# A change to a kernel

A Trainium2 kernel in raw Bass. Each change is traced through the code before it is run; then its result is given, and at the end why.

## The inputs

From the reference program:

~~~python
D_MODEL = 1024
BATCH = 1
SEQ = 256
DEPTH = 1
PLE_DIM = 256
EPS = 1e-6
ROPE_THETA = 10000.0
MOBA_HEADS = 8
MOBA_HEAD_DIM = 64
MOBA_BLOCK = 256
MOBA_TOPK = 3
MOBA_Q_CHUNK = 16
MOBA_WIDTH = MOBA_HEADS * MOBA_HEAD_DIM
MLA_HEADS = 8
MLA_Q_LORA = 256
MLA_KV_LORA = 128
MLA_NOPE_DIM = 64
MLA_ROPE_DIM = 32
MLA_V_DIM = 64
MLA_QK_DIM = MLA_NOPE_DIM + MLA_ROPE_DIM
MLA_WIDTH = MLA_HEADS * MLA_V_DIM
MLA_Q_BLOCK = 128
N_EXPERTS = 32
TOP_K = 4
D_EXPERT = 1024
SWIGLU_LIMIT = 7.0
SWIGLU_ALPHA = 1.702
EXPERT_ROW_BLOCK = 128
IN_SPLITS = (MOBA_WIDTH, MOBA_WIDTH, MOBA_WIDTH, MLA_Q_LORA, MLA_KV_LORA, MLA_ROPE_DIM, D_MODEL, D_MODEL)
D_IN = 3 * MOBA_WIDTH + MLA_Q_LORA + MLA_KV_LORA + MLA_ROPE_DIM + 2 * D_MODEL
DEPTH_2 = 2
CONV_WIDTH = D_MODEL // 2
CONV_HEADS = 8
CONV_K = 3
POOL_WIDTH = D_MODEL // 2
POOL_WINDOWS = (2, 4, 8, 16)
POOL_GROUPS = len(POOL_WINDOWS)
POOL_GROUP_DIM = POOL_WIDTH // POOL_GROUPS
MIX_WIDTH = CONV_WIDTH + POOL_WIDTH
def setup_inputs(seed=0):
    out = dict(first_inputs(seed))
    for name, value in second_inputs(seed + 1).items():
        if name != "x":
            out[name + "_2"] = value
    return out
def setup_inputs(seed=0):
    import zlib
    import numpy as np
    out = dict(_drawn_inputs(seed))
    spreads = {}
    factors = {'moba_q_norm': 3.107,
     'moba_k_norm': 3.696,
     'mla_q_lat_norm': 6.933,
     'mla_kv_lat_norm': 4.156,
     'mla_q_norm': 2.918,
     'mla_k_norm': 4.051,
     'b_gate_up': 7.992,
     'b_down': 8.0,
     'g_ple': 39.664,
     'b_ada_2': 3.136,
     'g_post_2': 4.135}
    for name, (base, spread) in spreads.items():
        noise = np.random.default_rng([zlib.crc32(name.encode()), seed]).standard_normal(out[name].shape)
        drawn = base * np.exp(spread * noise) if base else spread * noise
        out[name] = __import__('jax').numpy.asarray(drawn.astype(out[name].dtype))
    for name, factor in factors.items():
        out[name] = (out[name] * factor).astype(out[name].dtype)
    return out
~~~

## The kernel

This version passes the check below. Parts that the changes do not touch are left out, as marked.

~~~python
import numpy as np
import concourse.bass as bass
from concourse import mybir
from contextlib import ExitStack
P = 128
S, D = 256, 1024
HALVES = S // P
KC = D // P
HEADS, HD = 8, 64
QL, KVL, ROPE, QK = 256, 128, 32, 96
NOPE, VD = 64, 64
E, TOPK, F = 32, 4, 1024
CAP = 64
ROUNDS = S // CAP
PCOLS = ROUNDS * E
# ... lines 16 to 20 left out
NORMS = 9
FFN_NORM = 7
NEG = -1e30
# ... lines 24 to 30 stand in the diff
SLOTS3 = 8
HIGHS = 6
C_ID, C_BEFORE, C_ONES, C_SLOT = 0, P, 2 * P, 3 * P
# ... lines 34 to 40 left out
C_MHALF = C_THR + ROUNDS
# ... lines 42 to 48 left out
def shape_constants():
# ... lines 50 to 57 left out
    def rope(dim):
        half = dim // 2
        inv = np.float32(THETA) ** (-(np.arange(half, dtype=np.float32) / np.float32(half)))
        ang = np.arange(S, dtype=np.float32)[:, None] * inv[None, :].astype(np.float32)
# ... lines 62 to 66 left out
    for k in range(P):
        c[k, C_SEL + k % E:C_SEL + PCOLS:E] = 1.0
# ... lines 69 to 71 left out
    c[:, C_THR:C_THR + ROUNDS] = (np.arange(ROUNDS) + 1) * CAP
    c[:, C_MHALF] = -0.5
    inv = np.stack([1.0 / np.minimum(np.arange(1, S + 1), w) for w in POOL_WINDOWS]).astype(np.float32)
    return c, np.ascontiguousarray(np.broadcast_to(inv.reshape(1, -1), (P, 4 * S)))
def build(nc, t, out):
# ... lines 77 to 80 left out
    V, G, A, T = nc.vector, nc.gpsimd, nc.scalar, nc.tensor
    ds = bass.ds
    ctx = ExitStack()
    with ctx:
# ... lines 85 to 91 left out
        def sem(name):
            return ctx.enter_context(nc.semaphore(name))
        ring = sb("ring", [P, SLOTS, SLOT])
        X = sb("X", [P, HALVES, D])
        HN = sb("HN", [P, HALVES, D])
        HT = sb("HT", [P, KC, S])
        const = sb("const", [P, NCONST])
        arena = sb("arena", [P, 72 * 256])
        w_low = rounded("w_low", "ring", [P, SLOTS3, SLOT])
        ring_highs = rounded("ring_highs", "ring", [P, SLOTS - SLOTS3, SLOT], SLOTS3 * SLOT)
        arena_highs = rounded("arena_highs", "arena", [P, 4, SLOT])
        tok_low = rounded("tok_low", "HN", [P, HALVES, KC, P])
        tok_high = rounded("tok_high", "arena", [P, HALVES, KC, P], 48 * 256)
        bias = rounded("bias", "arena", [P, 3 * 512], 26 * 256)
        esel = rounded("esel", "arena", [P, 3, P], 23 * 256)
        pick = rounded("pick", "arena", [P, HALVES, 2, CAP], 22 * 256)
        HT_r, HN_r = rounded("HT_r", "HT", [P, KC, S]), rounded("HN_r", "HN", [P, KC, S])
        tabs = sb("tabs", [P, 4 * HALVES * HD + 4 * HALVES * ROPE])
        gains = sb("gains", [P, 2 * HD + 2 * QK + E])
# ... lines 111 to 113 left out
        wr = sb("wr", [P, KC, E])
        posm = sb("posm", [P, HALVES, PCOLS + 2])
        gain8 = sb("gain8", [P, KC])
        wtok = sb("wtok", [P, HALVES, PCOLS])
        st = sb("st", [P, 128])
        cwide = sb("cwide", [P, KC, 2 * ADA_COLS - 1])
        nextra = sb("nextra", [P, 1], i32)
        top_i = sb("top_i", [P, HALVES, 8], u32)
        ps = ctx.enter_context(nc.psum_tensor("ps", [P, 8, 512], fp32))
        def view(kb, n, pattern=None, **kw):
            a = arena[:, kb * 256:kb * 256 + n]
            return a.rearrange(pattern, **kw) if pattern else a
        ident = const[:, C_ID:C_ID + P]
        before = const[:, C_BEFORE:C_BEFORE + P]
        ones = const[:, C_ONES:C_ONES + P]
# ... lines 129 to 136 stand in the diff
        kTb = view(16, HEADS * S, "p (a b) -> p a b", a=HEADS)
        latT = [view(70, S), view(71, S), view(60, S)]
        mT = view(8, KC * S, "p (a b) -> p a b", a=KC)
        moba = [view(24 + 4 * i, HALVES * 512, "p (a b) -> p a b", a=HALVES) for i in range(3)]
        qTa = hn_flat[:, 0:D].rearrange("p (a b) -> p a b", a=4)
        kTa = hn_flat[:, D:2 * D].rearrange("p (a b) -> p a b", a=4)
        qm = view(36, HALVES * HEADS * QK, "p (a b) -> p a b", a=HALVES)
        km = view(42, HALVES * HEADS * QK, "p (a b) -> p a b", a=HALVES)
        wuq = view(48, 2 * 768, "p (a b) -> p a b", a=2)
        kv = view(48, HALVES * D, "p (a b) -> p a b", a=HALVES)
        merged = kv
        SQ = view(56, HALVES * 768)
        vec_rows = view(56, 2 * P, "p (a b) -> p a b", a=2)
        SW = view(62, 1024)
# ... lines 151 to 165 stand in the diff
        W3 = PAD + S
        U = view(32, 4 * W3, "p (a b) -> p a b", a=4)
        WA = arena[:, 36 * 256 + 64:36 * 256 + 64 + 4 * W3].rearrange("p (a b) -> p a b", a=4)
        WB = arena[:, 40 * 256 + 128:40 * 256 + 128 + 4 * W3].rearrange("p (a b) -> p a b", a=4)
        diag, conv = WB[:, :, PAD:W3], WA[:, :, PAD:W3]
        PL, SG, T1, UA = [view(45 + 4 * i, D) for i in range(4)]
# ... lines 172 to 179 stand in the diff
        mtab = [[tabs[:, (2 * i + j) * TM:(2 * i + j + 1) * TM] for j in range(2)] for i in range(2)]
        o = 4 * TM
        LT = HALVES * ROPE
        ltab = []
        for i in range(2):
            ltab.append([tabs[:, o + j * LT:o + (j + 1) * LT] for j in range(2)])
# ... lines 186 to 188 left out
        b_rt = gains[:, 2 * HD + 2 * QK:2 * HD + 2 * QK + E]
# ... lines 190 to 192 left out
        s_full s_free scored prob_done t_full t_free pv_done y_done
        gates_open merged_done half_out x_half wr_gained ffn_sums fT_high fT_low rt_full lg_ready mask_done expd pos_full
        tok_highs tok_lows routed
        ada_out ada_in chunk_used1 chunk_used2 chunk_used3
        bias_high bias_ready pick_ready pickw_ready esel0_ready esel1_ready xg_ready gather_done gu_used
        g_ready mid_ready sig_ready hid_ready scatT_done scat_ready hidT_full hidT_ready
        y_ready sc_ready sc_used
        pads_set ple_sums ple_sig x_cols x_ready
        l_sums l_hn l_pooled l_gp_sig l_ga_sig l_conv l_diag l_ysum l_tmp l_step
# ... lines 202 to 208 stand in the diff
        fullL, movedL = [sem(f"fullL_{p}") for p in range(4)], [sem(f"movedL_{p}") for p in range(4)]
        FIRST = 1
        def ordinals(uses):
# ... lines 212 to 217 left out
        N = None
# ... lines 219 to 221 left out
        order1 += [("A0", 0), ("B0", 0)] + [("ada1", i) for i in range(4)] + [("A1", 0), ("B1", 0)]
        order1 += [("ada1", i) for i in range(4, 8)] + [(name, kh) for name in ("o0", "o1") for kh in range(2)]
        order1 += [("ada1", i) for i in range(8, 2 * ADA_COLS)]
        at1 = {c: n for n, c in enumerate(order1)}
        def used1(name):
            return 1 + max(n for c, n in at1.items() if c[0] == name)
        U1, _, _ = ordinals([("vec", 2, N), ("hT0", 0, N), ("hT1", 1, N), ("q", 2, used1("q")), ("k", 0, used1("k")),
                             ("lat", 1, used1("lat")), ("v", 2, used1("v")), ("qTa", 0, N), ("kTa", 1, N),
                             ("latT", 2, N), ("qm0", 0, N), ("qm1", 1, N), ("kv0", 2, N), ("kv1", 0, N),
                             ("ga0", 2, used1("ga0")), ("ga1", 2, used1("ga1")),
                             ("qTb0", 2, N), ("qTb1", 0, N), ("kTb0", 1, N), ("mod0", 0, N), ("kTb1", 2, N),
# ... lines 233 to 242 stand in the diff
            p, fills, _, chunks = U1[name]
            if chunks:
                eng.wait_ge(s["chunk_used1"], chunks)
            else:
                eng.wait_ge(full1[p], fills + 1)
            return p
        def moved(eng, name):
            eng.wait_ge(moved1[U1[name][0]], U1[name][2] + 1)
            return U1[name][0]
        def free(pe, name):
            if U1[name][2]:
                pe.wait_ge(moved1[U1[name][0]], U1[name][2])
            return U1[name][0]
        def filled3(eng, name):
            p, fills, _, chunks = U3[name]
            if chunks:
                eng.wait_ge(s["chunk_used3"], chunks)
            else:
                eng.wait_ge(full3[p], fills + 1)
            return p
        def moved3_(eng, name):
            eng.wait_ge(moved3[U3[name][0]], U3[name][2] + 1)
            return U3[name][0]
# ... lines 266 to 276 left out
        RT_BANK, POS_BANK = 2 * U1["fT0"][0], 2 * U1["fT0"][0] + 1
# ... lines 278 to 281 left out
        def cols(a, i, l=None):
            return a[:, i:i + 1] if l is None else a[:, ds(l + i, 1)]
# ... lines 284 to 318 left out
        def slot3(n, tile=ring):
            return tile[:, n % SLOTS3, :]
        def high_of(m):
# ... lines 322 to 327 stand in the diff
            return ring[:, i % SLOTS, 0:a * b].rearrange("p (a b) -> p a b", a=a)
        gu_v = t["w_gate_up"].rearrange("a e (p q k) n -> (a e) q p k n", q=4, k=2)
        dn_v = t["w_down"].rearrange("a e (f p j) n -> (a e) f p j n", f=2, j=4)
        block = ctx.enter_context(nc.Block())
        @block.sync
        def _(sp):
            sp.dma_start(X[:], t["x"][0].rearrange("(h p) n -> p h n", p=P)).then_inc(s["x_in"], 16)
            sp.dma_start(const[:], t["consts"]).then_inc(s["const_in"], 16)
            sp.wait_ge(s["x_in"], 16)
            sp.wait_ge(s["vec_in"], 16 * 11)
            def ada_moved(l):
                sp.wait_ge(s["ada_out"], 4 * (l + 1))
                for r in range(4):
                    for c in range(4):
                        sp.dma_start(ada_mods[l][ADA_COLS * c:ADA_COLS * c + ADA_COLS, r, :],
                                     ada_rows[l][32 * r:32 * r + ADA_COLS, c * P:c * P + P]).then_inc(s["ada_in"], 16)
            for n, (src, a, b) in enumerate(chunks1):
                if n == used1("ada0") + SLOTS1 + 1:
                    ada_moved(0)
# ... lines 347 to 380 stand in the diff
            for h in range(HALVES):
                sp.wait_ge(s["x_ready"], 2 * LAYERS + h + 1)
                sp.dma_start(out[0, h * P:h * P + P, :], X[:, h, :]).then_inc(s["out_stored"], 16)
            sp.wait_ge(s["out_stored"], 16 * HALVES)
        @block.gpsimd
        def _(pool):
            G.memset(cwide[:], 0.0).then_inc(s["cwide_zero"], 1)
# ... lines 388 to 395 left out
            def table(dst, cos, sin, g, w):
                G.tensor_tensor(hv(dst[0]), hv(cos), b2(g, w), ALU.mult)
                h = w // 2
                G.tensor_tensor(hv(dst[1])[:, :, 0:h], hv(sin)[:, :, 0:h], b2(g[:, h:w], h), ALU.mult)
                return G.tensor_tensor(hv(dst[1])[:, :, h:w], hv(sin)[:, :, h:w], b2(g[:, 0:h], h), ALU.mult)
# ... lines 401 to 406 left out
            def power(w0, n):
                powers[0] += 1
                pool.wait_ge(s["pow_in"], powers[0])
                G.tensor_tensor(st[:, w0:w0 + n], st[:, w0:w0 + n],
                                const[:, C_MHALF:C_MHALF + 1].to_broadcast([P, n]),
                                ALU.pow).then_inc(s["pow_out"], 1)
            power(0, 2)
            power(16, 16)
            power(32, 16)
# ... lines 416 to 422 stand in the diff
                    rows = raw_bias[r0:r0 + E, :]
                    pool.dma_start(rows[:, 0:1024].rearrange("p (u n) -> p u n", u=2), gate_up[:, :, g, :]
                                   ).then_inc(s["bias_in"], 16)
                    pool.dma_start(rows[:, 1024:1536], t["b_down"][0, :, g * 512:g * 512 + 512]
                                   ).then_inc(s["bias_in"], 16)
            power(0, 1)
# ... lines 429 to 441 stand in the diff
                power(0, 2)
                power(0, 2)
        @block.scalar
        def _(act):
# ... lines 446 to 456 left out
            act.dma_start(gain8[:], t["g_ffn"][0].rearrange("(p k) -> p k", k=KC)).then_inc(s["gain_in"], 16)
            for src, i, r in rows:
                act.dma_start(vec_rows[r:r + src.shape[0], i, :], src).then_inc(s["vec_in"], 16)
            for dst, src in ((g_mq, t["moba_q_norm"]), (g_mk, t["moba_k_norm"]), (g_lq, t["mla_q_norm"]),
                             (g_lk, t["mla_k_norm"]), (b_rt, t["b_router"])):
                act.dma_start(dst, src[0].partition_broadcast(P)).then_inc(s["gain_in"], 16)
# ... lines 463 to 468 left out
            p = filled(act, "vec")
            A.copy(colA[:], ps[:, 2 * p, 0:NA])
            A.copy(colB[:], ps[:, 2 * p + 1, 0:NB]).then_inc(moved1[p], 1)
            act.wait_ge(moved1[p], 1)
            A.activation(st[:, 100:108], colB[:, B_C:B_C + KC], ACT.Sigmoid).then_inc(s["c_sigmoid"], 1)
            def scaled(p, done, dst, n, gain):
                for i in range(n):
                    last = A.activation(dst(i), flat(p, S, i * S), ACT.Copy, scale=gain(i))
                last.then_inc(done[p], 1)
            for j in range(2):
                scaled(filled(act, f"hT{j}"), moved1, lambda i: HT[:, 4 * j + i, :], 4,
                       lambda i: cols(colA, A_MIX + 4 * j + i))
            def move(name, dst, src):
                p = filled(act, name)
                A.copy(dst, src(p)).then_inc(moved1[p], 1)
# ... lines 484 to 489 left out
            scaled(filled(act, "latT"), moved1, lambda i: latT[i], 3, lambda i: cols(colA, A_LAT + i))
            act.wait_ge(s["pow_out"], 4)
            for h in range(HALVES):
                p = filled(act, f"qm{h}")
                A.activation(qm[:, h, :], flat(p, 768), ACT.Copy, scale=st[:, h:h + 1]).then_inc(moved1[p], 1)
            for h in range(HALVES):
                p = filled(act, f"kv{h}")
                A.activation(kv[:, h, :], flat(p), ACT.Copy, scale=st[:, 2 + h:3 + h]).then_inc(moved1[p], 1)
            def ada_out(l):
                act.wait_ge(s["chunk_used1"], used1(f"ada{l}"))
                for r in range(0, P, 32):
                    A.copy(ada_rows[l][r:r + ADA_COLS, :], ps[r:r + ADA_COLS, ADA_BANK, :]).then_inc(s["ada_out"], 1)
# ... lines 502 to 525 left out
            A.copy(bias[:], raw_bias).then_inc(s["bias_high"], 1)
            for h in range(HALVES):
# ... lines 528 to 536 left out
                A.activation(ex[:, h, :], lg[:, h, :], ACT.Exp, bias=st[:, 4 + h:5 + h]).then_inc(s["expd"], 1)
            ada_out(1)
            act.wait_ge(s["routed"], 1)
            extra = act.value_load(nextra[0:1, 0:1], min_val=0, max_val=ROUNDS - 1)
            with act.Fori(0, extra * PAIRS + PAIRS) as i:
                for e in range(2):
                    act.wait_ge(s["g_ready"], i * 2 + (e + 1))
                    A.activation(sig, glu, ACT.Sigmoid, scale=ALPHA).then_inc(s["sig_ready"], 1)
# ... lines 545 to 550 left out
                    A.copy(hidT, ps[:, 4, :]).then_inc(s["hidT_ready"], 1)
                    act.wait_ge(s["chunk_used2"], i * (2 * GROUPS) + (e * GROUPS + GROUPS))
# ... lines 553 to 556 left out
            def w_split(m):
# ... lines 558 to 561 left out
                A.copy(high_of(m), slot3(n)).then_inc(s["w_highs"], 1)
# ... lines 563 to 570 left out
            act.wait_ge(s["chunk_used2"], extra * (E * GROUPS) + E * GROUPS)
# ... lines 572 to 574 left out
            A.copy(pT, flat(p, 512).rearrange("p (a b) -> p a b", a=2)).then_inc(moved3[p], 1)
# ... lines 576 to 593 left out
            for l in range(LAYERS):
# ... lines 595 to 606 left out
                act.wait_ge(s["pads_set"], 4)
                A.copy(U[:, :, PAD:W3], flat(p).rearrange("p (a b) -> p a b", a=4)).then_inc(movedL[p], 1)
# ... lines 609 to 636 left out
        def _(dve):
# ... lines 638 to 661 left out
            def mod_columns(l, p, done, n):
                m = mods[:, l, :]
                V.tensor_tensor(m, ps[:, 2 * p, 0:24], colB[:, B_ADA + 24 * l:B_ADA + 24 * l + 24],
                                ALU.add).then_inc(done[p], 1)
                dve.wait_ge(done[p], n)
                run(V.scalar_tensor_tensor(m[:, 8:16], m[:, 8:16], 1.0, colA[:, A_PRE + 8 * l:A_PRE + 8 * l + 8],
                                           ALU.add, ALU.mult))
                run(V.tensor_tensor(m[:, 16:24], m[:, 16:24], colA[:, A_POST + 8 * l:A_POST + 8 * l + 8], ALU.mult))
                join()
# ... lines 671 to 724 left out
            def mla_step(i):
# ... lines 726 to 731 left out
                elif i % 3 == 1:
# ... lines 733 to 759 left out
            def normalise(br):
# ... lines 761 to 764 left out
                V.tensor_tensor(HN[:, br, :].rearrange("p (a d) -> p a d", d=HD),
                                flat(3).rearrange("p (a d) -> p a d", d=HD),
                                r.unsqueeze(2).to_broadcast([P, 16, HD]), ALU.mult).then_inc(s["y_done"], 1)
            for h0 in (0, HEADS):
                if h0:
                    mod_columns(0, filled(dve, "mod0"), moved1, U1["mod0"][2] + 1)
                for h in range(h0, h0 + HEADS + 1):
                    if h < h0 + HEADS:
                        score(h)
                    if h > h0:
                        out_of_t(h - 1)
                    if h0 == 0 and h < 6:
# ... lines 777 to 783 stand in the diff
                V.tensor_tensor(merged[:, :, part], gate[0][:, :, part], pair(p), ALU.mult).then_inc(moved1[p], 1)
                moved(dve, f"A{g}")
                p = filled(dve, f"B{g}")
                V.tensor_tensor(tmp, gate[1][:, :, part], pair(p), ALU.mult).then_inc(moved1[p], 1)
                moved(dve, f"B{g}")
                V.tensor_tensor(merged[:, :, part], merged[:, :, part], tmp, ALU.add).then_inc(s["merged_done"], 1)
                dve.wait_ge(s["merged_done"], g + 1)
            def x_sum(h):
                p, q = U1["o0"][0], U1["o1"][0]
                if h == 0:
                    dve.wait_ge(s["half_out"], 1)
                else:
                    dve.wait_ge(s["chunk_used1"], used1("o1"))
                for g, b in enumerate((p, q)):
                    part = X[:, h, g * 512:g * 512 + 512]
                    ins = V.tensor_tensor(part, part, ps[:, 2 * b + h, :], ALU.add)
                    if h:
                        ins.then_inc(moved1[b], 1)
                    elif g:
# ... lines 803 to 805 left out
                if h:
                    moved(dve, "o0")
                    moved(dve, "o1")
# ... lines 809 to 812 left out
            def columns_of_x(h):
                p = filled(dve, f"fT{h}")
                V.tensor_copy(HT[:, 4:8, h * P:h * P + P], flat(p, 512, 512).rearrange("p (a b) -> p a b", a=4)
                              ).then_inc(moved1[p], 1)
# ... lines 817 to 821 left out
            def low_part(h):
                dve.wait_ge(s["tok_highs"], h + 1)
                V.scalar_tensor_tensor(tok_low[:, h], X[:, h, :].rearrange("p (q k) -> p k q", k=KC), st[:, h:h + 1],
                                       tok_high[:, h].bitcast(fp32), ALU.mult, ALU.subtract).then_inc(s["tok_lows"], 1)
            def choose(h):
                dve.wait_ge(s["rt_full"], h + 1)
                run(V.scalar_tensor_tensor(lg[:, h, :], ps[:, RT_BANK, h * E:h * E + E], st[:, h:h + 1], b_rt,
                                           ALU.mult, ALU.add))
                join()
                run(V.max(top_v[:, h, :], lg[:, h, :]))
                join()
                V.tensor_scalar(st[:, 4 + h:5 + h], top_v[:, h, 0:1], -1.0, None, ALU.mult).then_inc(s["lg_ready"], 1)
                run(V.max_index(top_i[:, h, :], top_v[:, h, :], lg[:, h, :]))
                join()
                run(V.tensor_copy(top_f[:, h, :], top_i[:, h, :]))
                join()
                for j in range(TOPK):
                    idx = top_f[:, h, j:j + 1]
                    if j == 0:
                        ins = V.tensor_scalar(mask[:, h, :], slots[:, 0:E], idx, None, ALU.is_equal)
                    else:
                        ins = V.scalar_tensor_tensor(mask[:, h, :], slots[:, 0:E], idx, mask[:, h, :],
# ... lines 844 to 850 left out
            def shares(h):
                dve.wait_ge(s["expd"], h + 1)
                run(V.tensor_tensor(em[:, h, :], ex[:, h, :], mask[:, h, :], ALU.mult))
                join()
                run(V.tensor_reduce(st[:, 6 + h:7 + h], em[:, h, :], AX, ALU.add))
# ... lines 856 to 858 left out
                run(V.tensor_scalar(wtok[:, h, :].rearrange("p (r e) -> p r e", e=E),
                                    em[:, h, :].unsqueeze(1).to_broadcast([P, ROUNDS, E]), st[:, 6 + h:7 + h], None,
                                    ALU.mult))
            dve.wait_ge(s["bias_high"], 1)
            for r0 in (E, 64 + E):
                part = bias[r0:r0 + E, :]
                V.tensor_tensor(part, raw_bias[r0:r0 + E, :], part.bitcast(fp32), ALU.subtract
                                ).then_inc(s["bias_ready"], 1)
            run(V.memset(posm[:, :, PCOLS:PCOLS + 2], -1.0))
            run(V.memset(yslot[0], 0.0))
            V.memset(yslot[1], 0.0).then_inc(s["y_ready"], 1)
            V.memset(scat, 0.0).then_inc(s["scat_ready"], 1)
            x_sum(0)
            norm_of_x(0)
# ... lines 873 to 881 left out
            pos = ps[:, POS_BANK, 0:HALVES * E].rearrange("p (a b) -> p a b", a=HALVES)
            run(V.scalar_tensor_tensor(pm, pos, 1.0, mask, ALU.add, ALU.mult))
            run(V.tensor_reduce(st[:, 8:9], ps[:, POS_BANK, 2 * E:3 * E], AX, ALU.max))
            join()
            for r in range(ROUNDS):
                run(V.tensor_scalar(posm[:, :, r * E:r * E + E], pm, -1.0 - CAP * r, None, ALU.add))
            run(V.tensor_scalar(st[:, 12:12 + ROUNDS], const[:, C_THR:C_THR + ROUNDS], st[:, 8:9], None, ALU.is_lt))
            join()
            def pick_tokens(c):
                both = [P, HALVES, 2, CAP]
                V.tensor_tensor(pick[:], slots.rearrange("p (e n) -> p e n", e=2).unsqueeze(1).to_broadcast(both),
                                posm[:, :, ds(c, 2)].unsqueeze(3).to_broadcast(both), ALU.is_equal
                                ).then_inc(s["pick_ready"], 1)
            def gathered():
                V.tensor_tensor(xg, flat(1).rearrange("p (a b) -> p a b", a=KC),
                                gain8[:].unsqueeze(2).to_broadcast([P, KC, P]), ALU.mult).then_inc(s["xg_ready"], 1)
            def select(n, c, swapped):
                side = const[:, C_SIDE + CAP * swapped:C_SIDE + CAP * swapped + P]
                return V.tensor_scalar(esel[:, n, :], side, const[:, ds(c, 1)], None, ALU.mult)
            pick_tokens(0)
            low_part(1)
            run(V.tensor_reduce(st[:, 9:10], st[:, 12:12 + ROUNDS], AX, ALU.add))
            join()
            V.tensor_copy(nextra[:], st[:, 9:10]).then_inc(s["routed"], 1)
            select(0, C_SEL, 0).then_inc(s["esel0_ready"], 1)
            shares(1)
            join()
# ... lines 909 to 914 stand in the diff
                dve.wait_ge(s["sc_used"], n + FIRST)
                V.tensor_tensor(X[:, h, :], X[:, h, :], flat(3), ALU.add).then_inc(s["sc_used"], 1)
            with dve.Fori(0, extra * PAIRS + PAIRS) as i:
# ... lines 918 to 923 left out
                V.tensor_tensor(pickw[:, :, 0:2, :], pick[:].bitcast(fp32),
                                wtok[:, :, ds(i * 2, 2)].unsqueeze(3).to_broadcast(once), ALU.mult)
                V.tensor_tensor(pickw[:, :, 2, :], pick[:, :, 0, :].bitcast(fp32),
                                wtok[:, :, ds(i * 2, 1)].to_broadcast([P, HALVES, CAP]), ALU.mult
# ... lines 928 to 932 left out
                for e in range(2):
                    n = i * 2 + e
                    dve.wait_ge(s["chunk_used2"], i * (2 * GROUPS) + (e * GROUPS + 4))
                    V.tensor_scalar(glu, ps[:, 0, :], LIMIT, None, ALU.min).then_inc(s["g_ready"], 1)
                    V.tensor_scalar(upc, ps[:, 1, :], LIMIT, -LIMIT, ALU.min, ALU.max).then_inc(s["gu_used"], 1)
                    dve.wait_ge(s["g_ready"], n + 1)
                    dve.wait_ge(s["gu_used"], n + (1 + FIRST))
                    V.scalar_tensor_tensor(upc, upc, 1.0, glu, ALU.add, ALU.mult).then_inc(s["mid_ready"], 1)
                    dve.wait_ge(s["mid_ready"], n + 1)
                    dve.wait_ge(s["sig_ready"], n + 1)
                    V.tensor_tensor(hid, upc, sig, ALU.mult).then_inc(s["hid_ready"], 1)
                    if e == 0:
                        add_scattered(i * 2 + 1, 1)
                        dve.wait_ge(s["chunk_used2"], i * (2 * GROUPS) + GROUPS)
# ... lines 947 to 950 left out
            for h in range(HALVES):
                add_scattered(extra * E + (E + h), h)
            def w_split(m):
                dve.wait_ge(s["w_highs"], m + 1)
# ... lines 955 to 957 left out
            def columns(j, done, p, column):
                dve.wait_ge(done[0], done[1])
                for i in (4 * j + 2, 4 * j + 3):
                    last = column(HT[:, i, :], flat(p, S, i % 4 * S), i)
# ... lines 962 to 972 left out
            for j in range(2):
                p, fills, moves, _ = U3[f"hT{j}"]
                columns(j, (full3[p], fills + 1, moved3[p], moves + 1), p,
# ... lines 976 to 985 left out
            for g in range(2):
# ... lines 987 to 989 left out
                p = filled3(dve, f"pp{g}")
# ... lines 991 to 994 left out
                for h in range(HALVES):
# ... lines 996 to 999 left out
                        ins.then_inc(s["x_ready"], 1)
                    else:
# ... lines 1002 to 1008 stand in the diff
                def lrun(ins):
                    nl[0] += 1
# ... lines 1011 to 1035 left out
                dve.wait_ge(s["pads_set"], 4)
                def shifted(a, g0, by):
                    return a[:, g0:4, PAD - by:W3 - by]
                for dst, src, g0, by in ((WA, U, 0, 1), (WB, WA, 1, 2), (WA, WB, 2, 4), (WB, WA, 3, 8)):
                    lrun(V.tensor_tensor(shifted(dst, g0, 0), shifted(src, g0, 0), shifted(src, g0, by), ALU.add))
# ... lines 1041 to 1044 left out
                for g in range(4):
                    lrun(V.tensor_tensor(pl4[:, g, :], (WA if g % 2 == 0 else WB)[:, g, PAD:W3], iv4[:, g, :], ALU.mult))
                ljoin()
                V.tensor_tensor(pl4, pl4, U[:, :, PAD:W3], ALU.subtract).then_inc(s["l_pooled"], 1)
# ... lines 1049 to 1125 left out
        def _(pe):
# ... lines 1127 to 1137 left out
            T.transpose(ps[:, 2 * p + 1, 0:NB], vec_rows[0:NB, 1, :], ident[0:NB, 0:NB]).then_inc(full1[p], 1)
            pe.wait_ge(s["hn_done"], 2)
            for j in range(2):
                p = free(pe, f"hT{j}")
                features(p, lambda k, h: HN[:, h, (4 * j + k) * P:(4 * j + k + 1) * P]).then_inc(full1[p], 1)
# ... lines 1143 to 1165 left out
            def mod_sums(l, p, full):
                pe.wait_ge(s["ada_in"], 256 * (l + 1))
                for r in range(4):
                    last = T.matmul(ps[:, 2 * p, 0:24], ada_mods[l][0:24, r, :],
                                    ident[0:24, 0:24].rearrange("p (c j) -> p j c", c=4), start=r == 0, stop=r == 3)
                last.then_inc(full[p], 1)
# ... lines 1172 to 1176 left out
            for name, ready, x in (("qTa", "q_ready", moba[0]), ("kTa", "k_ready", moba[1])):
                pe.wait_ge(s[ready], 1)
                p = free(pe, name)
                features(p, lambda k, h: x[:, h, k * P:k * P + P]).then_inc(full1[p], 1)
# ... lines 1181 to 1183 left out
            features(p, lambda k, h: lat[:, h, k * P:k * P + P], 3).then_inc(full1[p], 1)
# ... lines 1185 to 1187 left out
            for h in range(HALVES):
# ... lines 1189 to 1193 left out
                last.then_inc(full1[p], 1)
            ada_parts(0, 8, 12)
            pe.wait_ge(s["wukv_in"], 16)
            for h in range(HALVES):
# ... lines 1198 to 1201 left out
                last.then_inc(full1[p], 1)
            def scores(h):
# ... lines 1204 to 1211 left out
                T.matmul(ps[:, bank, P:3 * P], q[:, P:S], k, start=True, stop=True).then_inc(s["s_full"], 1)
# ... lines 1213 to 1220 left out
            def weigh_values(h):
# ... lines 1222 to 1227 left out
                if h == 0:
                    pe.wait_ge(s["ada_out"], 4)
# ... lines 1230 to 1246 left out
            for tag, ready, x in (("qTb", "mlaq_ready", qm), ("kTb", "mlak_ready", km)):
                pe.wait_ge(s[ready], 1)
                for j in range(2):
                    p = free(pe, f"{tag}{j}")
                    features(p, lambda k, h: x[:, h, (4 * j + k) * QK:(4 * j + k + 1) * QK], w=QK
                             ).then_inc(full1[p], 1)
# ... lines 1253 to 1255 left out
            for h in range(HEADS, 2 * HEADS + 2):
# ... lines 1257 to 1261 left out
                if h >= HEADS + 2:
                    if h == HEADS + 2:
                        pe.wait_ge(s["y_done"], 1)
                    weigh_values(h - 2)
            for br, name in enumerate(("yTa", "yTb")):
                pe.wait_ge(s["y_done"], br + 1)
# ... lines 1268 to 1270 left out
                features(p, lambda k, h: HN[:, br, h * 512 + k * P:h * 512 + k * P + P]).then_inc(full1[p], 1)
# ... lines 1272 to 1283 left out
            for j in range(2):
                pe.wait_ge(s["merged_done"], j + 1)
                p = free(pe, f"mT{j}")
                features(p, lambda k, h: merged[:, h, (4 * j + k) * P:(4 * j + k + 1) * P]).then_inc(full1[p], 1)
# ... lines 1288 to 1300 left out
            def columns_of_x(h):
# ... lines 1302 to 1305 left out
                last.then_inc(full1[p], 1)
# ... lines 1307 to 1314 left out
            def count(n, half, h):
                return T.matmul(ps[:, POS_BANK, n:n + E], half, mask[:, h, :], start=h == n == 0, stop=h == 1 or n == 0,
# ... lines 1317 to 1328 left out
            count(E, ones, 0)
            count(2 * E, ones, 0)
# ... lines 1331 to 1334 left out
            count(E, before, 1)
            count(2 * E, ones, 1).then_inc(s["pos_full"], 1)
# ... lines 1337 to 1346 left out
            def scatter(h):
                for g in range(2):
                    last = T.matmul(ps[:, 6 + g, :], scat[:, h, g, :], yslot[g], start=True, stop=True)
                last.then_inc(s["sc_ready"], 1)
            def side_by_side(bank, lhsT, w, swapped, stop):
                for g in range(2):
                    at = 64 * (g ^ swapped)
                    last = T.matmul(ps[at:at + CAP, bank, :], lhsT, w(g), start=False, stop=stop)
                return last
# ... lines 1356 to 1360 left out
            for k in range(KC):
                for h, part in ((0, tok_high), (0, tok_low), (1, tok_high)):
                    gather_term(k // 4, k, h, part, k % 4 == h == 0 and part is tok_high)
            pe.wait_ge(s["tok_lows"], HALVES)
# ... lines 1365 to 1375 stand in the diff
                    if e == 0:
                        pe.wait_ge(s["esel0_ready"], i + 1)
                        pe.wait_ge(s["xg_ready"], i + 1)
                    else:
                        pe.wait_ge(s["esel1_ready"], i + 1)
                    add_bias(0, e, 0)
# ... lines 1382 to 1391 stand in the diff
                            pe.wait_ge(s["y_ready"], i * 2 + FIRST)
                            pe.wait_ge(s["scat_ready"], i + FIRST)
                            pe.wait_ge(s["sc_used"], i * 2 + FIRST)
# ... lines 1395 to 1412 left out
                    h4 = hid.rearrange("p (q j) -> p j q", j=4)
                    for j in range(4):
                        last = T.transpose(ps[:, 4, j * P:j * P + P], h4[:, j, :], ident)
                    last.then_inc(s["hidT_full"], 1)
                    pe.wait_ge(s["y_ready"], n + FIRST)
# ... lines 1418 to 1429 stand in the diff
                scatter(h)
            pe.wait_ge(s["p_in"], 16)
            p = U3["pT"][0]
            features(p, lambda k, h: pin[:, h, k * P:k * P + P], 2).then_inc(full3[p], 1)
            pe.wait_ge(s["sc_used"], extra * E + (E + 2 + FIRST))
            for j in range(2):
                p = U3[f"hT{j}"][0]
                features(p, lambda k, h: X[:, h, (4 * j + k) * P:(4 * j + k + 1) * P]).then_inc(full3[p], 1)
            moved3_(pe, "pT")
            pe.wait_ge(ring3[0], 16)
            for g in range(2):
                p = U3[f"pp{g}"][0]
                for h in range(HALVES):
                    for k in range(2):
                        last = T.matmul(ps[:, 2 * p + h, :], pT[:, k, h * P:h * P + P],
# ... lines 1445 to 1450 left out
            for g in range(2):
                p = U3[f"g{g}"][0]
                for kh in range(2):
# ... lines 1454 to 1457 left out
                    for h in range(HALVES):
                        for k in range(4):
                            last = terms(ps[:, 2 * p + h, :], [x[:, 4 * kh + k, h * P:h * P + P] for x in xT_r],
# ... lines 1461 to 1467 stand in the diff
                    p, _, moves, _ = UL[name]
                    pe.wait_ge(movedL[p], l * LM[p] + (moves + FIRST))
                    return p
# ... lines 1471 to 1474 left out
                def group(i):
# ... lines 1476 to 1478 left out
                    def half(c, kh, first):
                        for k in range(4 * kh, 4 * kh + 4):
                            last = terms(flat(p, S, c * S), [a[:, k % 4, c * P:c * P + P] for a in w[kh]],
                                         [x[:, k, :] for x in xT_r], first and k == 0, k == KC - 1)
# ... lines 1483 to 1500 left out
                for g in range(4):
                    last = T.matmul(flat(p, S, g * S), wpool[:, g, :], PL[:, g * S:g * S + S], start=True, stop=True)
# ... lines 1503 to 1546 left out
~~~

## The check

Each version is built for the chip and then run in the instruction-level simulator with its race detector on. The run must end, and the outputs must be finite and agree with the reference within bounds. A version can fail by a data race, a semaphore race, a deadlock, NaN or inf, wrong values, a read of memory that it has not written, or a refusal by the build. The simulator fills memory that was never written with NaN and refuses most reads of bytes that still belong to an earlier tile.

## Change 1, to the kernel above

~~~diff
--- before.py
+++ after.py
@@ -24,7 +24,10 @@
 POOL_WINDOWS = (2, 4, 8, 16)
 PAD = 16
 SLOTS = 12
-GROUPS = SLOTS // 2
+GROUPS = 6
+BINS = 8
+QUADS = E // 4
+PER_QUAD = 4 * GROUPS
 PAIRS = E // 2
 SLOT = 2048
 SLOTS1 = 12
@@ -129,8 +132,8 @@
         slots = const[:, C_SLOT:C_SLOT + P]
         causal = const[:, C_CAUSAL:C_CAUSAL + 3 * P]
         hn_flat = HN[:].rearrange("p a b -> p (a b)")
-        ada_rows = [view(24, 512), view(36, 512)]
-        ada_mods = [view(26, 512, "p (r n) -> p r n", r=4), view(38, 512, "p (r n) -> p r n", r=4)]
+        ada_rows = [view(24, 512), view(20, 512)]
+        ada_mods = [view(26, 512, "p (r n) -> p r n", r=4), view(16, 512, "p (r n) -> p r n", r=4)]
         gate = [view(0, HALVES * D, "p (a b) -> p a b", a=HALVES), view(24, HALVES * D, "p (a b) -> p a b", a=HALVES)]
         wukv = view(42, D)
         qTb = view(8, HEADS * S, "p (a b) -> p a b", a=HEADS)
@@ -151,15 +154,17 @@
         lat = view(66, HALVES * 416, "p (a b) -> p a b", a=HALVES)
         prob = view(66, 2 * 384, "p (a b) -> p a b", a=2)
         probT = view(69, 2 * 384, "p (a b) -> p a b", a=2)
-        lg, mask, ex, em, pm = [SQ[:, 64 * i:64 * i + 64].rearrange("p (a b) -> p a b", a=HALVES) for i in range(5)]
-        top_v = SQ[:, 320:336].rearrange("p (a b) -> p a b", a=HALVES)
-        top_f = SQ[:, 336:352].rearrange("p (a b) -> p a b", a=HALVES)
+        scratch = arena[:, 24 * 256 + 128:26 * 256]
+        lg, mask, ex, em, pm = [scratch[:, 64 * i:64 * i + 64].rearrange("p (a b) -> p a b", a=HALVES) for i in range(5)]
+        top_v = scratch[:, 320:336].rearrange("p (a b) -> p a b", a=HALVES)
+        top_f = scratch[:, 336:352].rearrange("p (a b) -> p a b", a=HALVES)
         xg = view(0, KC * P, "p (a b) -> p a b", a=KC)
-        glu, sig, upc, hid, hidT = [view(4 + 2 * i, 512) for i in range(5)]
-        yslot = [view(40 + 2 * i, 512) for i in range(2)]
+        yslot = [view(4 + 2 * i, 512) for i in range(2)]
+        glu, sig, upc, hid, hidT = [view(8 + 2 * i, 512) for i in range(5)]
         scat = view(18, 2 * HALVES * P, "p (h v b) -> p h v b", h=HALVES, v=2)
         pickw = view(20, HALVES * 3 * CAP, "p (h v b) -> p h v b", h=HALVES, v=3)
-        raw_bias = view(62, 3 * 512)
+        raw_bias = view(0, 3 * 512)
+        more_bins = [view(32, 2 * SLOT, "p (a b) -> p a b", a=2), view(56, 2 * SLOT, "p (a b) -> p a b", a=2)]
         w_high = [ring_highs[:, i, :] for i in range(4)] + [arena_highs[:, i, :] for i in range(2)]
         xT_r, yT_r = [[arena_highs[:, i, :].rearrange("p (a b) -> p a b", a=KC), low[:]]
                       for i, low in ((2, HT_r), (3, HN_r))]
@@ -172,8 +177,8 @@
         Z = arena[:, 61 * 256:61 * 256 + 4 * (S + 2)].rearrange("p (a b) -> p a b", a=4)
         invw = arena[:, 65 * 256 + 32:65 * 256 + 32 + D]
         wpool = arena[:, 69 * 256 + 64:69 * 256 + 64 + 512].rearrange("p (a b) -> p a b", a=4)
-        pin = view(57, HALVES * 256, "p (a b) -> p a b", a=HALVES)
-        pT = view(59, 2 * S, "p (a b) -> p a b", a=2)
+        pin = tabs[:, 0:HALVES * 256].rearrange("p (a b) -> p a b", a=HALVES)
+        pT = tabs[:, 0:2 * S].rearrange("p (a b) -> p a b", a=2)
         YG = view(49, 2 * D, "p (a b) -> p a b", a=HALVES)
         yT3 = hn_flat.rearrange("p (a b) -> p a b", a=KC)
         TM = HALVES * HD
@@ -202,7 +207,7 @@
         w_highs w_lows x_highs x_lows y_lows""".split()
         s = {n: sem(n) for n in names}
         ring1 = [sem(f"ring1_{i}") for i in range(SLOTS1)]
-        ring2 = [sem(f"ring2_{i}") for i in range(GROUPS)]
+        ring2 = [sem(f"ring2_{i}") for i in range(BINS)]
         ring3 = [sem(f"ring3_{i}") for i in range(SLOTS3)]
         full1, moved1 = [sem(f"full1_{p}") for p in range(4)], [sem(f"moved1_{p}") for p in range(4)]
         full3, moved3 = [sem(f"full3_{p}") for p in range(4)], [sem(f"moved3_{p}") for p in range(4)]
@@ -233,10 +238,10 @@
                              ("gb0", 2, used1("gb0")), ("gb1", 2, used1("gb1")), ("yTa", 2, N), ("yTb", 0, N),
                              ("A0", 1, used1("A0")), ("B0", 2, used1("B0")), ("A1", 0, used1("A1")),
                              ("B1", 1, used1("B1")), ("mT0", 2, N), ("mT1", 0, N), ("o0", 1, used1("o0")),
-                             ("o1", 2, used1("o1")), ("fT0", 0, N), ("fT1", 2, N)])
+                             ("o1", 2, used1("o1")), ("fT0", 0, N), ("fT1", 2, N), ("mod1", 2, N)])
         ADA_BANK = 7
         U3, _, _ = ordinals([("pT", 2, N), ("pp0", 0, 1), ("pp1", 2, 1), ("hT0", 1, N), ("hT1", 3, N),
-                             ("g0", 1, 3), ("g1", 3, 5), ("ada1", 0, N)])
+                             ("g0", 1, 3), ("g1", 3, 5)])
         UL, LF, LM = ordinals([("hT0", 0, N), ("hT1", 1, N), ("up", 2, 2), ("gp", 3, 4), ("ua", 0, 6), ("mix", 1, N),
                                ("ca", 2, 8), ("ba", 3, 10), ("ga", 0, 12), ("gpb", 1, N), ("y0", 2, 15), ("y1", 3, 16)])
         def filled(eng, name):
@@ -322,6 +327,9 @@
             return w_high[(m - 4 if m >= 4 else m) % HIGHS]
         def chunk_parts(m):
             return [a.rearrange("p (a b) -> p a b", a=4) for a in (high_of(m), slot3(m + 1, w_low))]
+        def bin2(s):
+            b = s % BINS
+            return ring[:, 2 * b:2 * b + 2, :] if b < SLOTS // 2 else more_bins[b - SLOTS // 2]
         def slot1(n, a, b):
             return ring[:, n % SLOTS1, 0:a * b].rearrange("p (a b) -> p a b", a=a)
         def slot(i, a, b):
@@ -347,34 +355,46 @@
                 if n >= SLOTS1:
                     sp.wait_ge(s["chunk_used1"], n - SLOTS1 + 1)
                 sp.dma_start(slot1(n, a, b), src).then_inc(ring1[n % SLOTS1], 16)
-            def expert(e, used):
-                for q in range(GROUPS):
-                    used(q)
-                    two = ring[:, 2 * q:2 * q + 2, :]
-                    if q < 4:
-                        src = gu_v[ds(e, 1), q].rearrange("e p k n -> (e p) k n")
-                        sp.dma_start(two, src).then_inc(ring2[q], 16)
-                    else:
-                        src = dn_v[ds(e, 1), q - 4].rearrange("e p j n -> (e p) j n")
-                        sp.dma_start(two.rearrange("p a (b n) -> p (a b) n", b=2), src).then_inc(ring2[q], 16)
+            def load(e, s):
+                q, two = s % GROUPS, bin2(s)
+                if q < 4:
+                    src = gu_v[ds(e, 1), q].rearrange("e p k n -> (e p) k n")
+                    sp.dma_start(two, src).then_inc(ring2[s % BINS], 16)
+                else:
+                    src = dn_v[ds(e, 1), q - 4].rearrange("e p j n -> (e p) j n")
+                    sp.dma_start(two.rearrange("p a (b n) -> p (a b) n", b=2), src).then_inc(ring2[s % BINS], 16)
+            def quad(e, used):
+                for s in range(PER_QUAD):
+                    used(s)
+                    load(e + s // GROUPS, s)
             def phase1_left(q):
                 of_chunks = [n for n in range(N1) if n % SLOTS1 // 2 == q]
                 if of_chunks:
                     sp.wait_ge(s["chunk_used1"], max(of_chunks) + 1)
-            expert(0, phase1_left)
-            ada_moved(1)
-            with sp.Fori(0, E - 1) as before_e:
-                expert(before_e + 1, lambda q: sp.wait_ge(s["chunk_used2"], before_e * GROUPS + (q + 1)))
+            sp.wait_ge(s["y_done"], 2)
+            for k in range(GROUPS, BINS):
+                load(1, k)
+            for k in range(PER_QUAD):
+                if k < GROUPS:
+                    phase1_left(k)
+                elif k >= BINS:
+                    sp.wait_ge(s["chunk_used2"], k - BINS + 1)
+                if k < GROUPS or k >= BINS:
+                    load(k // GROUPS, k)
+                if k == GROUPS:
+                    ada_moved(1)
+            with sp.Fori(0, QUADS - 1) as i:
+                quad(i * 4 + 4, lambda k: sp.wait_ge(s["chunk_used2"], i * PER_QUAD + (PER_QUAD + k - BINS + 1)))
             sp.wait_ge(s["routed"], 1)
             extra = sp.value_load(nextra[0:1, 0:1], min_val=0, max_val=ROUNDS - 1)
             with sp.If(extra > 0):
                 with sp.Fori(0, extra) as r:
-                    with sp.Fori(0, E) as e:
-                        expert(e, lambda q: sp.wait_ge(s["chunk_used2"],
-                                                       r * (E * GROUPS) + e * GROUPS + ((E - 1) * GROUPS + q + 1)))
+                    with sp.Fori(0, QUADS) as i:
+                        quad(i * 4, lambda k: sp.wait_ge(s["chunk_used2"], r * (E * GROUPS) + i * PER_QUAD
+                                                         + (E * GROUPS + k - BINS + 1)))
             for n, (src, a, b) in enumerate(chunks3):
                 if n < SLOTS3:
-                    sp.wait_ge(s["chunk_used2"], extra * (E * GROUPS) + ((E - 1) * GROUPS + n // 2 + 1))
+                    sp.wait_ge(s["chunk_used2"], extra * (E * GROUPS) + (E * GROUPS - BINS + n // 2 + 1))
                 else:
                     sp.wait_ge(s["chunk_used3"], n - SLOTS3 + 1)
                 sp.dma_start(slot3(n).rearrange("p (a b) -> p a b", a=a), src).then_inc(ring3[n % SLOTS3], 16)
@@ -416,7 +436,7 @@
             power(0, 4)
             power(16, 16)
             power(32, 16)
-            pool.wait_ge(s["y_done"], 2)
+            pool.wait_ge(s["merged_done"], 2)
             gate_up = t["b_gate_up"][0].rearrange("e (u g n) -> e u g n", u=2, g=2)
             for g in range(2):
                 for r0 in (64 * g, 64 * g + E):
@@ -429,13 +449,12 @@
             power(1, 1)
             pool.wait_ge(s["routed"], 1)
             pool.dma_start(pin, t["p"][0, 0].rearrange("(h p) n -> p h n", p=P)).then_inc(s["p_in"], 16)
+            extra = pool.value_load(nextra[0:1, 0:1], min_val=0, max_val=ROUNDS - 1)
+            pool.wait_ge(s["chunk_used2"], extra * (E * GROUPS) + E * GROUPS)
             pool.dma_start(invw, t["inv_windows"]).then_inc(s["inv_in"], 16)
-            for z, n in ((U, PAD), (Z, 2)):
+            for z, n in ((U, PAD), (Z, 2), (WA, PAD), (WB, PAD)):
                 G.memset(z[:, :, 0:n], 0.0).then_inc(s["pads_set"], 1)
             power(0, 2)
-            filled3(pool, "ada1")
-            for z in (WA, WB):
-                G.memset(z[:, :, 0:PAD], 0.0).then_inc(s["pads_set"], 1)
             for l in range(LAYERS):
                 pool.wait_ge(movedL[1], l * LM[1] + FIRST)
                 pool.dma_start(wpool, t["w_pool_2"][l].rearrange("g c d -> c g d")).then_inc(s["wpool_in"], 16)
@@ -777,7 +796,7 @@
                         mla_step(h)
                 normalise(h0 // HEADS)
             dve.wait_ge(s["gates_open"], 2)
-            tmp = SQ[:, 0:HALVES * 512].rearrange("p (a b) -> p a b", a=HALVES)
+            tmp = view(16, HALVES * 512).rearrange("p (a b) -> p a b", a=HALVES)
             for g in range(2):
                 part = slice(g * 512, g * 512 + 512)
                 p = filled(dve, f"A{g}")
@@ -909,6 +928,7 @@
             dve.wait_ge(s["routed"], 1)
             dve.wait_ge(s["gather_done"], 1)
             gathered()
+            mod_columns(1, filled(dve, "mod1"), moved1, U1["mod1"][2] + 1)
             extra = dve.value_load(nextra[0:1, 0:1], min_val=0, max_val=ROUNDS - 1)
             def add_scattered(n, h):
                 dve.wait_ge(s["sc_ready"], n + 1)
@@ -1002,7 +1022,6 @@
                         run(ins)
                 if not g:
                     join()
-            mod_columns(1, filled3(dve, "ada1"), moved3, 1)
             nl = [0]
             for l in range(LAYERS):
                 m0 = 4 + 16 * l
@@ -1365,11 +1384,11 @@
             for k in range(KC):
                 last = gather_term(k // 4, k, 1, tok_low, False)
             last.then_inc(s["gather_done"], 1)
-            pe.wait_ge(s["ada_out"], 8)
+            mod_sums(1, free(pe, "mod1"), full1)
             pe.wait_ge(s["bias_ready"], 2)
             pe.wait_ge(s["routed"], 1)
             extra = pe.value_load(nextra[0:1, 0:1], min_val=0, max_val=ROUNDS - 1)
-            with pe.Fori(0, extra * PAIRS + PAIRS) as i:
+            def pair_of_experts(i, s0, loaded):
                 for e in range(2):
                     n = i * 2 + e
                     pe.wait_ge(s["gu_used"], n + FIRST)
@@ -1382,10 +1401,10 @@
                     add_bias(1, e, 1)
                     for k in range(KC):
                         if k % 2 == 0:
-                            pe.wait_ge(ring2[k // 2], n * 16 + 16)
+                            two = loaded(s0 + e * GROUPS + k // 2)
                         x = xg[:, k, e * CAP:e * CAP + CAP]
-                        side_by_side(0, x, lambda g: ring[:, k, g * 512:g * 512 + 512], 0, k == KC - 1)
-                        last = side_by_side(1, x, lambda g: ring[:, k, F + g * 512:F + g * 512 + 512], 0, k == KC - 1)
+                        side_by_side(0, x, lambda g: two[:, k % 2, g * 512:g * 512 + 512], 0, k == KC - 1)
+                        last = side_by_side(1, x, lambda g: two[:, k % 2, F + g * 512:F + g * 512 + 512], 0, k == KC - 1)
                         if k % 2:
                             last.then_inc(s["chunk_used2"], 1)
                         if e == 0 and k == 3:
@@ -1418,12 +1437,17 @@
                     add_bias(5, 2 * e, 2)
                     pe.wait_ge(s["hidT_ready"], n + (1 + FIRST))
                     for f in range(2):
-                        pe.wait_ge(ring2[4 + f], n * 16 + 16)
-                        w = ring[:, 8 + 2 * f:10 + 2 * f, :].rearrange("p a (b n) -> p (a b) n", b=2)
+                        w = loaded(s0 + e * GROUPS + 4 + f).rearrange("p a (b n) -> p (a b) n", b=2)
                         for j in range(4):
                             last = side_by_side(5, hidT[:, j * P + f * CAP:j * P + f * CAP + CAP],
                                                 lambda g: w[:, j, g * 512:g * 512 + 512], e, f == 1 and j == 3)
                         last.then_inc(s["chunk_used2"], 1)
+            with pe.Fori(0, extra * QUADS + QUADS) as i:
+                def loaded(k):
+                    pe.wait_ge(ring2[k % BINS], i * (16 * PER_QUAD // BINS) + 16 * (k // BINS + 1))
+                    return bin2(k)
+                pair_of_experts(i * 2, 0, loaded)
+                pair_of_experts(i * 2 + 1, 2 * GROUPS, loaded)
             pe.wait_ge(s["y_ready"], extra * E + (E + FIRST))
             for h in range(HALVES):
                 pe.wait_ge(s["sc_used"], extra * E + (E + h + FIRST))
@@ -1461,7 +1485,6 @@
                                          [a[:, k, :] for a in w], kh + k == 0, 4 * kh + k == KC - 1)
                     last.then_inc(s["chunk_used3"], 1)
             pe.wait_ge(s["l_tmp"], 2)
-            mod_sums(1, U3["ada1"][0], full3)
             for l in range(LAYERS):
                 m0 = 4 + 16 * l
                 def lfree(name):
~~~

### Trace

1. The diff in order, with arena offsets in KB (256 fp32).
 - Constants: GROUPS 6, BINS 8, QUADS 8, PER_QUAD 24.
 - `ada_rows[1]` goes to 20-22 and `ada_mods[1]` to 16-18.
 - Router scratch goes to 24.5-26, `yslot` to 4-8, `glu..hidT` to 8-18, `raw_bias` to 0-6. `more_bins` takes 32-48 and 56-72.
 - `pin` and `pT` move to `tabs[0:512]`.
 - `ring2` has 8 semaphores. U1 gains `mod1` on p=2 and U3 loses `ada1`. `bin2` is new.
 - SP: `load`, `quad`, an early fill of bins 6 and 7, new waits for the loops and for chunks3.
 - Pool: the bias waits for merged_done 2. The pads and `invw` wait for all of chunk_used2.
 - DVE: `tmp` at 16-20, `mod_columns(1)` before the expert loop.
 - PE: `mod_sums(1)` before the loop, and four experts per trip.

2. Phase 2 map: xg 0-4, yslot 4-8, glu/sig/upc/hid/hidT 8-18, scat 18-20, pickw 20-21.5, pick 22-23, esel 23-24.5, scratch from 24.5 with 352 of 384 elements used, bias 26-32, bin 6 at 32-48, tok_high 48-56, bin 7 at 56-72. The persistent buffers do not overlap. The overlaps in time are raw_bias with xg/yslot, ada_rows[1] with pickw, and ada_mods[1] with hidT.

3. Are the ada overlaps ordered? Act writes ada_rows[1] in `ada_out(1)`, after expd, long after kTb (16-24) was read. SP waits `ada_out` 8 and issues 16 DMAs, so ada_in ends at 512. PE waits `256 * (l + 1)` = 512, does the sums and increments full1[2]. DVE passes `mod_columns(1, ...)` before its Fori, where pickw is written. Act writes hidT only after PE's later `hidT_full`. Both overlaps are ordered. `tmp` at 16-20 precedes merged_done, hence lg_ready and ada_out(1).

4. Raw bias at 0-6 lies on gate[0]. Pool waits `merged_done` 2, which follows both reads of gate[0]. Act copies all of it to `bias`, at 26-32 over gate[1], and gate[1]'s reads are also behind merged_done. DVE waits bias_high, reads rows E and 64+E, then clears yslot[0] at 4-6. That is a write after a read in one DVE stream. The Trainium skill's VectorE page warns of stale reads after writes on one engine, but says the next op starts only when the pipe empties; here the earlier op is the reader and a posm memset lies between. No stale value can arise. xg comes later on the same engine.

5. Bins 6 and 7 at `y_done` 2. What was there: moba[2] 32-36, qm/km 36-48, SQ, SW, lat, prob, probT 56-72. `normalise(1)` reads the finished value sums, so PE's reads of probT are over, and the scores and transposes of qm and km precede them. After that printed code uses gate[1] (24-32), merged (48-56) and tmp, now 16-20. The scratch of `norm_of_x` is in omitted lines; nothing printed places it in a bin. SP reaches this wait after issuing every phase 1 chunk, so y_done does not depend on an unissued load.

6. Load counts. Startup: s=6,7 load expert 1, q 0 and 1, first. Then s=0..5 load expert 0 after `phase1_left`, ada_moved(1) follows, s=8 waits chunk_used2 1, and s=23 waits 16 and loads expert 3, q=5. Loop i=0, k=0: expert 4, wait 24-8+1=17, exactly when s=16 (bin 0) is consumed. i=6, k=23: expert 31, wait 144+24+16=184, global s=191, predecessor s=183. Right. An extra round, r=0, i=0, k=0, waits 192-7=185, global s=192, also right.

7. PE side: does `i * (16 * PER_QUAD // BINS) + 16 * (k // BINS + 1)` fit? It is i*48 plus 16, 32 or 48. Bin 6 at k=6 wants 16, k=14 wants 32, k=22 wants 48; middle trip i=3, k=0 wants 160, the tenth fill of bin 0. Trip 7, k=23 wants 384 = 24 fills. Each bin is refilled only after its reader, which had waited for the previous fill, so no two DMAs in flight share a semaphore, as the Trainium skill's DMA page demands. `two` keeps its value for odd k. The second pair gets i*2+1 and s0=12, so n runs 4i+2, 4i+3.

8. The name `s` in `load`, `quad` and `bin2` hides the semaphore dict. Inside them only `ring2[...]` is used, and the `used` lambdas close over the outer `s`. No wrong lookup.

9. Chunks3: slots 2b, 2b+1 are bin b<4. 192 is a multiple of 8, so its last use is S-8+b and the wait S-8+n//2+1 is exact. Ring slots 8-11 (bins 4, 5) now finish at S-3 and S-2, before their former S-1 and S. The act lines before its full wait are omitted, but bins 4 and 5 are not later than before.

10. yslot now lies in arena_highs[0] (0-8) and PE's last scatters still read it. Who writes w_high[4]? `(m - 4 if m >= 4 else m) % HIGHS` first gives 4 at m=8. `chunk_parts` pairs m with slot m+1, so chunk 9, whose DMA waits `chunk_used3` 2. Those increments are issued on PE after the scatters. Closed. arena_highs[2], over scat, waits on transposes of X behind the same scatters.

11. `pin` and `pT` share tabs[0:512] of 768. The pin DMA waits routed, after all rope uses by DVE. PE's transposes finish before full3, and only then does act write pT. An in-place reuse that is ordered.

12. Pads, U, Z, WA, WB and invw lie in bins 6 and 7. Pool waits chunk_used2 = S, the last read of bin 7. Four memsets give pads_set 4. Pool's next `power(0, 2)` serves phase 3, so no loop on DVE waits for it. `value_load` follows routed.

13. PSUM for mod1: p=2, bank 4. Free waits for fT1's move; routing matmuls already needed all HT columns. Bank 4 is next written by PE behind hid_ready (or pickw products), both from DVE inside its loop, after mod_columns. Whether act also increments moved1 for fT1 is in omitted lines. Bank 7: the dropped wait on `ada_out` 8 is implied by ada_in 512. Gather banks 2, 3 and RT/POS 0, 1 are apart.

14. Cycle check: DVE mod_columns waits PE, PE waits SP's ada_moved(1), SP waits act's ada_out(1), act waits lg_ready, already given by DVE. SP's ada_moved comes before its first chunk_used2 wait, so PE not having entered its loop blocks nothing. U3's `ada1` was last, so the other ordinals stand, and `mods` for layer 1 is joined before phase 3.

15. Nothing printed fails. The riskiest access is the early DMA into 32-48 and 56-72, closed by `sp.wait_ge(s["y_done"], 2)` together with moves such as those of tmp, scratch and raw_bias; the residue is the unseen scratch of `norm_of_x` and the count of moved1[2]. The forecast is a pass.

Verdict before the run: it passes the check (chance of passing: 77 in 100).

### Result

The version failed with a data race.

~~~text
RaceCondition: Single-core race (core 0)
WRITE(arena) without proper synchronization with prior op READ(arena) which is DVE instruction #157, but this WRITE is only synchronized with DVE instructions through #156.
Prior Instruction I-1556 : DVE TensorTensor wait:S[bias_high]>=1 out=[dt.float32r@bias_54_set+49152:[[1536, 32], [1, 1536]]] in=[dt.float32@arena_set+589824:[[18432, 32], [1, 1536]], dt.float32@bias_54_set+49152:[[1536, 32], [1, 1536]]] op=AluOpType.subtract  update:S[bias_ready]++1
Current Instruction I-1559 : DVE Memset out=[dt.float32@arena_set+1024:[[18432, 128], [1, 512]]] mode=Const constant=0  update:S[dve_step]++1
~~~

## Trying a fix

The message names two DVE accesses. The prior one, I-1556 (DVE #157), is the `r0 = E` subtract: offset 589824 is 32 * 18432, and it reads 1536 elements of `raw_bias`. The current one, I-1559, clears `yslot[0]`, elements 1024 to 1535, on all partitions, knowing DVE completions only through #156. The change set this off by placing `raw_bias` at `view(0, 3 * 512)` and `yslot` at `view(4 + 2 * i, 512)`. The `r0 = 64 + E` subtract has the same hazard. Issue order and the `posm` memset supply no completion wait. A repair that keeps the new map must order both subtracts before the memset. They already increment `bias_ready`, so a DVE wait for 2 suffices and keeps the new map. It also covers `gathered`, which later writes `xg` at 0-4; `yslot[1]` starts at 1536 and misses `raw_bias`.

~~~diff
--- before.py
+++ after.py
@@ -884,4 +884,5 @@
                 V.tensor_tensor(part, raw_bias[r0:r0 + E, :], part.bitcast(fp32), ALU.subtract
                                 ).then_inc(s["bias_ready"], 1)
+            dve.wait_ge(s["bias_ready"], 2)
             run(V.memset(posm[:, :, PCOLS:PCOLS + 2], -1.0))
             run(V.memset(yslot[0], 0.0))
~~~

Both counted increments come from DVE subtracts already issued, and they need only `bias_high`, so the wait cannot deadlock. It orders both reads before `yslot[0]` and `xg` are written; PE's own wait for 2 is unaffected. No count or memory is added. The remaining risk is a second fault hidden by this one: the left-out scratch of `norm_of_x` might lie in the early-filled bins, or the left-out moves of `fT1` might upset `mod1`. A pass is more likely. Chance of passing: 76 in 100.

The patched version passed the check.

The pass confirms the missing wait on `bias_ready` as the only fault that this check found; the patched version was not run on a chip. The patch cures the race. The feared faults in the scratch of `norm_of_x` and in `mod1`, both guesses at left-out lines, did not show.

## Why change 1 failed

The detector does not count program order on DVE as order for a write after a read; the message shows this, since it refuses a pair from that one engine. Before the change, `raw_bias` at `view(62, 3 * 512)` and `yslot` from view 40 shared no bytes, so the same instruction sequence needed no wait.

On a chip harm is unlikely (not run). The Trainium skill calls VectorE's queue strict FIFO, and its measured stale case is a read after a write that one intervening DVE op removes. Here a later write follows the read, with the second subtraction and the posm memset between.

The trace in hindsight. Step 4 found the exact pair and closed it wrongly: "That is a write after a read in one DVE stream", ending with "No stale value can arise". It took the emptying of the pipe for order that the race detector grants. The page it leans on calls the DRAIN no data-visibility fence and adds that a next op that is not held starts earlier. Step 15's "Nothing printed fails" repeats the mistake: both accesses are printed, and no wait orders them.

The printed code hinted at the detector's demand. DVE waits on its own increments at many places. One is the same kind of pair: `dve.wait_ge(s["merged_done"], g + 1)` stands after DVE's last read of `tmp` and before its next write of `tmp`. Between the subtraction and the yslot memset the failing version has no such wait. Step 1 had recorded both moves that put the two buffers on shared bytes.

The load and semaphore counts in steps 6, 7 and 9 recount correctly.

To carry over. When a change moves two buffers that DVE uses onto shared bytes, look for a semaphore wait between DVE's last read of the one and its first write of the other. The wait must cover the completion of that read, directly or through a chain of waits on other engines. For such a pair on DVE this race detector accepted neither queue order nor intervening instructions in its place.
